# Three recurrent mixers, output projection, gated feed-forward block and final norm

A Trainium2 kernel in Tile, and a series of changes to it. Each change is traced through the code, then its result is given.

The kernel projects 512 tokens through `w_in`, runs an SSD and an mLSTM mixer in chunks of 128 tokens and an LRU mixer over all 512, and stages their results in DRAM for `w_out`. Most products split both fp32 operands into a high and a low `F32R` part and issue three matmuls into one PSUM bank. The gated feed-forward part runs `seven(j)` for 11 column blocks: it forms gate and up from a 2 x 2 block product with seven multiplications, using operand sums in `xs` (pools `vpool` and `xpool`) and weight sums in `s` and `v` (tags `k1` and `k2`). The blocks accumulate in six banks of `ps_ac`, and `swiglu` stores the activations to `at_d` for the down product. The scheduler derives semaphores from reads and writes of tiles, and a tile's slot comes back when its last reader or writer has finished.

## The inputs

The reference program's inputs, by name, type and shape:

~~~text
x: float32 [1, 512, 2048]
norm1_w: float32 [1, 2048]
w_in: float32 [1, 2048, 10272]
ssd_conv_w: float32 [1, 4, 4096]
ssd_conv_b: float32 [1, 4096]
ssd_dt_bias: float32 [1, 32]
ssd_a_log: float32 [1, 32]
ssd_d: float32 [1, 32]
ssd_norm_w: float32 [1, 2048]
lru_conv_w: float32 [1, 4, 1024]
lru_conv_b: float32 [1, 1024]
lru_w_a: float32 [1, 16, 64, 64]
lru_b_a: float32 [1, 1024]
lru_w_x: float32 [1, 16, 64, 64]
lru_b_x: float32 [1, 1024]
lru_lambda: float32 [1, 1024]
ml_conv_w: float32 [1, 4, 1024]
ml_conv_b: float32 [1, 1024]
ml_w_q: float32 [1, 256, 4, 4]
ml_w_k: float32 [1, 256, 4, 4]
ml_w_v: float32 [1, 256, 4, 4]
ml_w_if: float32 [1, 3072, 8]
ml_b_if: float32 [1, 8]
ml_norm_w: float32 [1, 1024]
w_out: float32 [1, 4096, 2048]
norm2_w: float32 [1, 2048]
w_gate_up: float32 [1, 2048, 11264]
w_down: float32 [1, 5632, 2048]
norm_f_w: float32 [2048]
~~~

## The kernel

This version passes the check below. Parts that the changes do not touch are left out, as marked.

~~~python
from contextlib import ExitStack
import numpy as np
import concourse.bass as bass
import concourse.tile as tile
from concourse import mybir
F32 = mybir.dt.float32
F32R = mybir.dt.float32r
AF = mybir.ActivationFunctionType
ALU = mybir.AluOpType
PSUM = bass.MemoryType.PSUM
DRAM = bass.MemoryType.DRAM
P = 128
T = 512
NCH = 4
KD = 16
NF = 44
FB = 4
NB = NF // FB
NG = 8
EPS = 1e-6
BIG = 3.0e38
GELU_C = 0.7978845608028654
V_N1, V_N2, V_NF = 0, 16, 32
V_SCW, V_SCB = 48, 176
V_LCW, V_LCB = 208, 240
V_MCW, V_MCB = 248, 280
V_SN, V_D = 288, 304
V_BA, V_BX, V_LAM, V_MN = 320, 328, 336, 344
NV = 352
LRU_AT = (0, 0, 1, 2, 4, 6)
YA_EARLY = 16
def unit_order():
    o = []
    for g in range(NG):
        o += [("B", g), ("C", g), ("X", 2 * g), ("X", 2 * g + 1), ("Z", 2 * g), ("Z", 2 * g + 1)]
    lru = [[("LG", i), ("LX", i)] for i in range(8)]
    o += sum(lru[:LRU_AT[0]], []) + [("MX", i) for i in range(8)] + sum(lru[LRU_AT[0]:LRU_AT[1]], [])
    for h in range(4):
        o += [("MO", 2 * h), ("MO", 2 * h + 1)] + sum(lru[LRU_AT[1 + h]:LRU_AT[2 + h]], [])
    return o + sum(lru[LRU_AT[5]:], [])
FIRST = dict(Z=0, X=2048, B=4096, C=5120, LG=6176, LX=7200, MX=8224, MO=9248)
C_DT = 6144
UNITS = unit_order()
def trunk(tc, A, out):
# ... lines 45 to 47 left out
    const = ctx.enter_context(tc.tile_pool(name="const", bufs=1))
    wpool = ctx.enter_context(tc.tile_pool(name="wpool", bufs=1))
    dram = ctx.enter_context(tc.tile_pool(name="dram", bufs=1, space=DRAM))
    ps_mm_cm = tc.tile_pool(name="ps_mm", bufs=3, space=PSUM)
    ps_mm = ps_mm_cm.__enter__()
    ps_sm_cm = tc.tile_pool(name="ps_sm", bufs=5, space=PSUM)
    ps_sm = ps_sm_cm.__enter__()
    def bank(name):
        return ps_sm.tile([P, T], F32, name=name, tag="sm")
    def tt(eng, o, a, b, op):
        eng.tensor_tensor(out=o, in0=a, in1=b, op=op)
    def stt(o, a, s, b, op0, op1):
        dve.scalar_tensor_tensor(out=o, in0=a, scalar=s, in1=b, op0=op0, op1=op1)
    def actf(o, a, f, **kw):
        act.activation(out=o, in_=a, func=f, **kw)
    vecs = const.tile([P, NV], F32, name="vecs")
    sync.dma_start(out=vecs, in_=A["vecs"])
    rows = const.tile([36, 4], F32, name="rows")
    cmat = const.tile([P, 2 * P + 36 + 32], F32, name="cmat")
    ident, negmask, sel, sel32 = cmat[:, 0:P], cmat[:, P:2 * P], cmat[:, 2 * P:2 * P + 36], cmat[:, 2 * P + 36:]
    ones = const.tile([P, P], F32, name="ones")
    pool.memset(ones, 1.0)
    one4 = const.tile([P, P], F32, name="one4")
# ... lines 71 to 73 left out
    eps = const.tile([P, 1], F32, name="eps")
    pool.memset(eps, EPS)
    half = const.tile([P, NV], F32, name="half")
    def vc(i, n=1):
        return vecs[:, i:i + n]
    def hv(i, n=1):
        return half[:, i:i + n]
    loaded = {}
    def load(src, h, ahead=False):
        early = isinstance(src, int)
        if early and not ahead and (src, h) in loaded:
            return loaded.pop((src, h))
        r = wpool.tile([P, 8 * P], F32, name="raw", tag="raw", bufs=3)
        s = A["w_in"][src] if early else src
        sync.dma_start(out=r, in_=s[:, h * 8 * P:(h + 1) * 8 * P])
        if ahead:
            loaded[src, h] = r
        return r
    def weights(src):
        parts = []
        for h in range(2):
            r = load(src, h)
            hi = wpool.tile([P, 8 * P], F32R, name="whi", tag="whi", bufs=3)
            lo = wpool.tile([P, 8 * P], F32R, name="wlo", tag="wlo", bufs=3)
            actf(hi, r, AF.Copy)
            tt(dve, lo, r, hi.bitcast(F32), ALU.subtract)
            parts.append((hi, lo))
        return [tuple(x[:, k % 8 * P:(k % 8 + 1) * P] for x in parts[k // 8]) for k in range(16)]
    def product(ps, w, xs, cols=slice(0, T)):
        n = len(w)
        for k in range(n):
            (wh, wl), (xh, xl) = w[k], xs[k]
            pe.matmul(ps, lhsT=wh, rhs=xh[:, cols], start=k == 0, stop=False)
            pe.matmul(ps, lhsT=wh, rhs=xl[:, cols], start=False, stop=False)
            pe.matmul(ps, lhsT=wl, rhs=xh[:, cols], start=False, stop=k == n - 1)
    def unit(src, xs):
        ps = ps_mm.tile([P, T], F32, name="mm", tag="mm")
        product(ps, weights(src), xs)
        return ps
    def split_scaled(pl, x, w, tag):
        hi = pl.tile([P, T], F32R, name=tag + "h", tag=tag + "h")
        lo = pl.tile([P, T], F32R, name=tag + "l", tag=tag + "l")
        actf(hi, x, AF.Copy, scale=w)
        stt(lo, x, w, hi.bitcast(F32), ALU.mult, ALU.subtract)
        return hi, lo
    def split(pl, x, tag):
        hi = pl.tile([P, T], F32R, name=tag + "h", tag=tag + "h")
        lo = pl.tile([P, T], F32R, name=tag + "l", tag=tag + "l")
        actf(hi, x, AF.Copy)
        tt(dve, lo, x, hi.bitcast(F32), ALU.subtract)
        return hi, lo
    def mean_rsqrt(ps, n, pl, tag):
        r = pl.tile([P, n], F32, name=tag, tag=tag, bufs=1)
        actf(r, ps[:, 0:n], AF.Sqrt, scale=1.0 / (KD * P), bias=eps)
        dve.reciprocal(out=r, in_=r)
        return r
    def chunk_cumsum(o, x, n):
        for c in range(NCH):
            s = slice(c * P, (c + 1) * P)
            dve.tensor_tensor_scan(out=o[:, s], data0=ones[0:n, :], data1=x[:, s], initial=0.0,
                                   op0=ALU.mult, op1=ALU.add)
    def log1p_exp_neg(e, n, w, pl, **kw):
        r = pl.tile([n, w], F32, name="l1_r", **kw)
        p = pl.tile([n, w], F32, name="l1_p", **kw)
        r2 = pl.tile([n, w], F32, name="l1_r2", **kw)
# ... lines 139 to 148 left out
    upool_cm = tc.tile_pool(name="upool", bufs=16, reuse_waits="tile")
    upool = upool_cm.__enter__()
    mix_cm = tc.tile_pool(name="mix", bufs=2, reuse_waits="tile")
    mix = mix_cm.__enter__()
    u = []
    with tc.tile_pool(name="start", bufs=1, side="right", reuse_waits="tile") as st:
        wdt = st.tile([P, KD, 32], F32, name="wdt")
# ... lines 156 to 158 left out
        for q in range(4):
            xq = st.tile([P, 4, T], F32, name=f"xq{q}")
# ... lines 161 to 163 left out
            if q < 3:
                load(q, 0, ahead=True)
            if q == 2:
                sync.dma_start(out=rows, in_=A["rows"])
# ... lines 168 to 171 left out
            for k in range(4 * q, 4 * q + 4):
                hi = upool.tile([P, T], F32R, name="uh", tag="uh")
                lo = upool.tile([P, T], F32R, name="ul", tag="ul")
                if k % 2:
                    pool.tensor_scalar(out=hi, in0=xq[:, k % 4], scalar1=vc(V_N1 + k), scalar2=None, op0=ALU.mult)
                else:
                    actf(hi, xq[:, k % 4], AF.Copy, scale=vc(V_N1 + k))
                stt(lo, xq[:, k % 4], vc(V_N1 + k), hi.bitcast(F32), ALU.mult, ALU.subtract)
                u.append((hi, lo))
            sq = st.tile([P, 4, T], F32, name="sqq", tag="sqq", bufs=2)
# ... lines 182 to 184 left out
        part = st.tile([P, T], F32, name="part", tag="part", bufs=2)
        actf(part, ps_q, AF.Copy)
        ps = bank("ps_rs")
        pe.matmul(ps, lhsT=one4, rhs=part, start=True, stop=True)
        rsb = mean_rsqrt(ps, T, upool, "rsb")
        part = st.tile([P, T], F32, name="part", tag="part", bufs=2)
        actf(part, ps_t, AF.Copy)
        ps_t = bank("ps_t2")
        pe.matmul(ps_t[0:32, :], lhsT=sel32, rhs=part, start=True, stop=True)
    dve.tensor_scalar(out=half, in0=vecs, scalar1=0.5, scalar2=None, op0=ALU.mult)
    index = {n: i for i, n in enumerate(UNITS)}
    def project(kind, i):
        return unit(index[kind, i], u)
    def conv(ps, w, b, tile_i, ntiles, silu, dst):
        cin, o = dst
        pool.memset(cin[:, 0:3], 0.0)
        tt(dve, cin[:, 3:3 + T], ps, rsb, ALU.mult)
        v = hv if silu else vc
        a = mix.tile([P, T], F32, name="cacc", tag="cacc") if silu else o
        actf(a, cin[:, 3:3 + T], AF.Identity, scale=v(w + 3 * ntiles + tile_i), bias=v(b + tile_i))
        for j in (2, 1, 0):
            stt(a, cin[:, j:j + T], v(w + j * ntiles + tile_i), a, ALU.mult, ALU.add)
        if silu:
            t = mix.tile([P, T], F32, name="ct", tag="t0")
# ... lines 209 to 211 left out
    def new_cin():
        return mix.tile([P, T + 3], F32, name="cin", tag="cin")
    y_dram = [dram.tile([P, T], F32, name=f"y{i}") for i in range(32)]
    stat_d = dram.tile([NG, T], F32, name="stat_d")
    with tc.tile_pool(name="ssd", bufs=2, side="right", reuse_waits="tile") as sp:
        dx = sp.tile([32, T], F32, name="dx", tag="csb", bufs=7)
        dl = sp.tile([32, T], F32, name="dl", tag="csb", bufs=7)
# ... lines 219 to 224 left out
        an = const.tile([32, 1], F32, name="an")
# ... lines 226 to 228 left out
        cs = sp.tile([32, T], F32, name="cs", tag="csb", bufs=7)
        chunk_cumsum(cs, dx, 32)
        cend = const.tile([32, NCH], F32, name="cend")
        dve.tensor_copy(cend, cs[:, P - 1::P])
        cs_d = dram.tile([32, T], F32, name="cs_d")
        cend_d = dram.tile([32, NCH], F32, name="cend_d")
        sync.dma_start(out=cs_d, in_=cs)
        sync.dma_start(out=cend_d, in_=cend)
        ps = bank("ps_tok")
        for i, src in enumerate((dl, cs)):
            for c in range(NCH):
                o = (i * NCH + c) * 32
                pe.transpose(out=ps[:, o:o + 32], in_=src[:, c * P:(c + 1) * P], identity=ident[0:32, 0:32])
        tok = sp.tile([P, 2, NCH, 32], F32, name="tok", bufs=1)
        dve.tensor_copy(tok.rearrange("p a c h -> p (a c h)"), ps[:, 0:256])
        dt_tok, cs_tok = tok[:, 0], tok[:, 1]
        cend_b = sp.tile([P, 32, NCH], F32, name="cend_b", bufs=1)
        sync.dma_start(out=cend_b.rearrange("p h c -> p (h c)"),
                       in_=cend_d.rearrange("h c -> (h c)").unsqueeze(0).to_broadcast([P, 32 * NCH]))
        wtok = sp.tile([P, NCH, 32], F32, name="wtok", bufs=1)
        tt(dve, wtok, cend_b.rearrange("p h c -> p c h"), cs_tok, ALU.subtract)
        actf(wtok, wtok, AF.Exp)
        tt(dve, wtok, wtok, dt_tok, ALU.mult)
        dec = sp.tile([P, NCH, 32], F32, name="dec", bufs=1)
        actf(dec, cend_b.rearrange("p h c -> p c h"), AF.Exp)
        for g in range(NG):
            bT = conv(project("B", g), V_SCW, V_SCB, 16 + g, 32, True, (new_cin(), sp.tile([P, T], F32, name="bT")))
            cT = conv(project("C", g), V_SCW, V_SCB, 24 + g, 32, True, (new_cin(), sp.tile([P, T], F32, name="cT")))
            xsT = [conv(project("X", 2 * g + j), V_SCW, V_SCB, 2 * g + j, 32, True,
                        (new_cin(), sp.tile([P, T], F32, name="xsT", tag="xsT", bufs=3))) for j in range(2)]
            zs = []
            for j in range(2):
                ps = project("Z", 2 * g + j)
                zh = mix.tile([P, T], F32, name="zh", tag="cacc")
                tt(dve, zh, ps, rsb, ALU.mult)
                z = sp.tile([P, T], F32, name="zs", tag="zs", bufs=3)
# ... lines 265 to 270 left out
            btok = sp.tile([P, NCH, P], F32, name="btok", bufs=1)
            actf(btok.rearrange("p c n -> p (c n)"), ps, AF.Copy)
            ps_s = bank("ps_s")
            for c in range(NCH):
                pe.matmul(ps_s[:, c * P:(c + 1) * P], lhsT=bT[:, c * P:(c + 1) * P],
                          rhs=cT[:, c * P:(c + 1) * P], start=True, stop=True)
            sc = sp.tile([P, T], F32, name="sc", bufs=1)
            actf(sc, ps_s, AF.Copy)
            gsum = None
            for j in range(2):
# ... lines 281 to 284 left out
                xd = sp.tile([P, NCH, P], F32, name="xd")
                xw = sp.tile([P, NCH - 1, P], F32, name="xw")
# ... lines 287 to 292 left out
                for c in range(NCH - 1):
                    pe.matmul(ps[:, c * P:(c + 1) * P], lhsT=btok[:, c, :], rhs=xw[:, c, :], start=True, stop=True)
                hs = sp.tile([P, NCH - 1, P], F32, name="hs", bufs=1)
                dve.tensor_copy(hs[:, 0, :], ps[:, 0:P])
# ... lines 297 to 301 left out
                ecs = sp.tile([P, T], F32, name="ecs")
                ps_d = bank("ps_d")
                es = []
                for i in range(2):
                    h = h0 + i
                    e = sp.tile([P, T], F32, name="csb", tag="csb", bufs=7)
                    sync.dma_start(out=e, in_=cs_d[h:h + 1, :].to_broadcast([P, T]))
                    actf(ecs[i * 64:(i + 1) * 64, :], e[i * 64:(i + 1) * 64, :], AF.Exp)
                    for c in range(NCH):
                        s = slice(c * P, (c + 1) * P)
                        stt(e[:, s], e[:, s], cs_tok[:, c, h:h + 1], negmask, ALU.subtract, ALU.add)
                    actf(e, e, AF.Exp)
                    tt(dve, e, e, sc, ALU.mult)
                    es.append(e)
                for c in range(NCH):
                    s = slice(c * P, (c + 1) * P)
                    for i in range(2):
                        pe.matmul(ps_d[i * 64:(i + 1) * 64, s], lhsT=xd[:, c, i * 64:(i + 1) * 64],
                                  rhs=es[i][:, s], start=True, stop=True)
                ps_o = bank("ps_o")
                for c in range(1, NCH):
                    s = slice(c * P, (c + 1) * P)
                    pe.matmul(ps_o[:, s], lhsT=hs[:, c - 1, :], rhs=cT[:, s], start=True, stop=True)
                y = sp.tile([P, T], F32, name="y")
                stt(y, xsT[j], vc(V_D + 2 * g + j), ps_d, ALU.mult, ALU.add)
                tt(dve, ecs[:, P:], ecs[:, P:], ps_o[:, P:], ALU.mult)
                tt(pool, y[:, P:], y[:, P:], ecs[:, P:], ALU.add)
                tt(pool, y, y, zs[j], ALU.mult)
                sync.dma_start(out=y_dram[2 * g + j], in_=y)
                sq = sp.tile([P, T], F32, name="gsq")
                actf(sq, y, AF.Square, scale=0.5)
                if j == 0:
                    gsum = sq
                else:
                    tt(pool, sq, sq, gsum, ALU.add)
            ps = bank("ps_g")
            for c in range(NCH):
                pe.matmul(ps[32 * c:32 * c + 32, 0:P], lhsT=ones[:, 0:32], rhs=sq[:, c * P:(c + 1) * P],
                          start=True, stop=True)
            gs = sp.tile([P, P], F32, name="gs", bufs=1)
            actf(gs, ps[:, 0:P], AF.Copy)
            sync.dma_start(out=stat_d[g].rearrange("(c t) -> c t", c=NCH), in_=gs[0:P:32, :])
        gst = const.tile([P, 32], F32, name="gst")
# ... lines 345 to 347 left out
        grs_d = dram.tile([NG, T], F32, name="grs_d")
        sync.dma_start(out=grs_d.rearrange("g (a b) -> (g a) b", b=32), in_=gst)
    sp2 = const.tile([P, 2, 8], F32, name="sp2")
    se = const.tile([P, 8], F32, name="se")
# ... lines 352 to 358 left out
    def lru(i):
        ps = project("LG", i)
        ge = mix.tile([P, T], F32, name="ge")
        gv = mix.tile([P, T], F32, name="gv", tag="cacc")
        tt(dve, ge, ps, rsb, ALU.mult)
        actf(gv, ge, AF.Square)
        dve.tensor_scalar(out=gv, in0=gv, scalar1=0.044715, scalar2=1.0, op0=ALU.mult, op1=ALU.add)
        tt(pool, gv, gv, ge, ALU.mult)
        actf(gv, gv, AF.Tanh, scale=GELU_C)
        stt(ge, gv, 1.0, ge, ALU.add, ALU.mult)
        xc = mix.tile([P, T], F32, name="xc", bufs=1)
        conv(project("LX", i), V_LCW, V_LCB, i, 8, False, (new_cin(), xc))
        lbd = mix.tile([P, 2, P], F32, name="lbd", bufs=1)
        sync.dma_start(out=lbd.rearrange("p a b -> p (a b)"), in_=A["lru_bd"][i])
        tr = mix.tile([P, T], F32, name="tr", bufs=1)
        ti = mix.tile([P, T], F32, name="ti", bufs=1)
        for k, (o, b) in enumerate(((tr, V_BA), (ti, V_BX))):
            ps = bank("ps_l")
            pe.matmul(ps, lhsT=lbd[:, k, :], rhs=xc, start=True, stop=True)
            actf(o, ps, AF.Sigmoid, bias=vc(b + i))
        tt(dve, xc, xc, ti, ALU.mult)
        th, q = ti, tr
        a = mix.tile([P, T], F32, name="la", tag="t0")
        m = mix.tile([P, T], F32, name="lm", tag="cacc")
# ... lines 383 to 390 left out
        stt(q, a, 1.0, th, ALU.add, ALU.mult)
        tt(pool, xc, xc, q, ALU.mult)
        hh = mix.tile([P, T], F32, name="hh", tag="cacc")
        dve.tensor_tensor_scan(out=hh, data0=a, data1=xc, initial=0.0, op0=ALU.mult, op1=ALU.add)
# ... lines 395 to 398 left out
    with tc.tile_pool(name="ml", bufs=1, side="right", reuse_waits="tile") as mp:
        mx, mc = [], []
        for i in range(8):
            cin = mp.tile([P, T + 3], F32, name=f"mx{i}")
            o = mp.tile([P, T], F32, name=f"mc{i}")
            conv(project("MX", i), V_MCW, V_MCB, i, 8, True, (cin, o))
            mx.append(cin[:, 3:3 + T])
            mc.append(o)
        for i in range(LRU_AT[0], LRU_AT[1]):
            lru(i)
        wif = mp.tile([P, 3, 8, 4, 8], F32, name="wif", tag="va")
        sync.dma_start(out=wif.rearrange("p a b c d -> p (a b c d)"), in_=A["w_if"])
        w4 = mp.tile([P, 5, 8, 4], F32, name="w4")
# ... lines 412 to 415 left out
        weff = mp.tile([P, 2, 8, 32], F32, name="weff", tag="tot")
        pool.memset(weff, 0.0)
        for n, a in enumerate((0, 2)):
            tt(dve, wif[:, a, :, 0:2], wif[:, a, :, 0:2], wif[:, a, :, 2:4], ALU.add)
# ... lines 420 to 426 left out
        gsum = mp.tile([P, T], F32, name="gsum", tag="w", bufs=9)
        actf(gsum, ps, AF.Copy)
        ps = bank("ps_gs")
        pe.matmul(ps[0:36, :], lhsT=sel, rhs=gsum, start=True, stop=True)
        def row(n):
            return mp.tile([4, T], F32, name=n, tag="w", bufs=9)
        ig, lf, t1 = row("ig"), row("lf"), row("t1")
        actf(ig, ps[0:4, :], AF.Identity, bias=rows[0:4, 2:3])
        actf(lf, ps[32:36, :], AF.Identity, bias=rows[32:36, 2:3])
        stt(t1, lf, -1.0, lf, ALU.mult, ALU.min)
        actf(t1, t1, AF.Exp)
        lp = log1p_exp_neg(t1, 4, T, mp, tag="w", bufs=9)
        stt(lf, lf, 0.0, lp, ALU.min, ALU.subtract)
        bc = t1
        chunk_cumsum(bc, lf, 4)
        G = [row(n) for n in ("a_r", "si_r", "em_r", "pw_r")]
        a_r, si_r, em_r, pw_r = G
        tt(dve, a_r, ig, bc, ALU.subtract)
        R = lp
        m = mp.tile([4, NCH], F32, name="m")
        pool.memset(m, 0.0)
        for c in range(NCH):
            s = slice(c * P, (c + 1) * P)
            last = slice((c + 1) * P - 1, (c + 1) * P)
            dve.tensor_tensor_scan(out=R[:, s], data0=a_r[:, s], data1=a_r[:, s], initial=m[:, c:c + 1],
                                   op0=ALU.max, op1=ALU.max)
            dve.tensor_scalar(out=si_r[:, s], in0=R[:, s], scalar1=m[:, c:c + 1], scalar2=None, op0=ALU.subtract)
            dve.tensor_scalar(out=pw_r[:, s], in0=a_r[:, s], scalar1=R[:, last], scalar2=None, op0=ALU.subtract)
            if c < NCH - 1:
                tt(dve, m[:, c + 1:c + 2], bc[:, last], R[:, last], ALU.add)
        tt(dve, em_r, bc, R, ALU.add)
        actf(si_r, si_r, AF.Exp, scale=-1.0)
        actf(em_r, em_r, AF.Exp, scale=-1.0)
        actf(pw_r, pw_r, AF.Exp)
        R_d = dram.tile([4, T], F32, name="R_d")
        sync.dma_start(out=R_d, in_=R)
        so = mp.tile([4, NCH], F32, name="so")
        dve.tensor_copy(so, si_r[:, P - 1::P])
        so_d = dram.tile([4, NCH], F32, name="so_d")
        sync.dma_start(out=so_d, in_=so)
        sold = mp.tile([P, 4 * NCH], F32, name="sold")
# ... lines 468 to 473 left out
        gt = mp.tile([P, 4, NCH, 4], F32, name="gt")
        dve.tensor_copy(gt.rearrange("p k c h -> p (k c h)"), ps[:, 0:64])
        for h in range(4):
            gates = []
            for e in range(2):
                og = mp.tile([P, T], F32, name="og", tag="og", bufs=2)
# ... lines 480 to 483 left out
            bdv = mp.tile([P, 2, P], F32, name="bdv")
            sync.dma_start(out=bdv.rearrange("p a b -> p (a b)"), in_=A["ml_bdv"][h])
            Rb = mp.tile([P, T], F32, name="Rb", tag="w", bufs=9)
            sync.dma_start(out=Rb, in_=R_d[h:h + 1, :].to_broadcast([P, T]))
            qT, kT, kt = [], [], []
            for e in range(2):
                i = 2 * h + e
                q = mp.tile([P, T], F32, name="qT", tag="w", bufs=9)
                k = mp.tile([P, T], F32, name="kT", tag="w", bufs=9)
                for j in range(4):
                    mcj = mc[i]
                    if j:
                        mcj = mp.tile([P, T], F32, name="mcj", tag="mcj", bufs=3)
                        for c in range(4):
                            sync.dma_start(out=mcj[c::4, :], in_=mc[i][(c + j) % 4::4, :])
                    for o, a in ((q, 0), (k, 1)):
                        w = w4[:, 3 + a, i, j:j + 1]
                        if j == 0:
                            actf(o, mcj, AF.Copy, scale=w)
                        else:
                            stt(o, mcj, w, o, ALU.mult, ALU.add)
                actf(k, k, AF.Copy, scale=1.0 / 16)
# ... lines 506 to 508 left out
                kk = mp.tile([P, NCH - 1, P], F32, name="kt", tag="w", bufs=9)
# ... lines 510 to 513 left out
            va = mp.tile([P, NCH, 258], F32, name="va")
            pool.memset(va[:, :, 256:257], 1.0)
            pool.memset(va[:, :, 257:258], 0.0)
            for c2 in range(2):
                ps = bank("ps_v")
                for c in range(2):
                    for e in range(2):
                        o = (2 * c + e) * P
                        pe.matmul(ps[:, o:o + P], lhsT=mx[2 * h + e][:, (2 * c2 + c) * P:(2 * c2 + c + 1) * P],
                                  rhs=bdv[:, e, :], start=True, stop=True)
                dve.tensor_copy(va[:, 2 * c2:2 * c2 + 2, 0:256], ps.rearrange("p (c d) -> p c d", c=2))
            ps = bank("ps_qk")
# ... lines 526 to 529 left out
            for c in range(NCH):
                s = slice(c * P, (c + 1) * P)
                stt(Rb[:, s], Rb[:, s], gt[:, 0, c, h:h + 1], negmask, ALU.subtract, ALU.subtract)
            actf(Rb, Rb, AF.Exp, scale=-1.0)
            tt(dve, Rb, Rb, ps, ALU.mult)
            tot = mp.tile([P, NCH, 258], F32, name="tot")
            st = None
            for c in range(NCH):
                s = slice(c * P, (c + 1) * P)
                ps = bank("ps_n")
                pe.matmul(ps[:, 0:258], lhsT=Rb[:, s], rhs=va[:, c, :], start=True, stop=True)
                if c == 0:
                    actf(tot[:, 0, :], ps[:, 0:258], AF.Copy)
                else:
                    ps2 = bank("ps_i")
                    for e in range(2):
# ... lines 546 to 548 left out
                if c < NCH - 1:
                    vw = mp.tile([P, 258], F32, name="vw", tag="vw", bufs=1)
                    pool.tensor_scalar(out=vw, in0=va[:, c, :], scalar1=gt[:, 3, c, h:h + 1], scalar2=None, op0=ALU.mult)
                    new = []
                    for e in range(2):
                        ps = bank("ps_c")
                        pe.matmul(ps[:, 0:258], lhsT=kt[e][:, c, :], rhs=vw, start=True, stop=True)
                        cn = mp.tile([P, 258], F32, name="cn", tag="cn", bufs=4)
                        if c == 0:
                            dve.tensor_copy(cn, ps[:, 0:258])
                        else:
                            stt(cn, st[e], sold[:, h * NCH + c:h * NCH + c + 1], ps[:, 0:258], ALU.mult, ALU.add)
                        new.append(cn)
                    st = new
            den = tot[:, :, 256:257].rearrange("p c o -> p (c o)")
            d1 = mp.tile([P, NCH], F32, name="d1", tag="d1", bufs=2)
            stt(d1, den, -1.0, den, ALU.mult, ALU.max)
            tt(dve, d1, d1, gt[:, 2, :, h], ALU.max)
            ri = mp.tile([P, NCH], F32, name="ri", tag="ri", bufs=2)
            dve.reciprocal(out=ri, in_=d1)
            mv = mp.tile([P, NCH, 2], F32, name="mv", tag="mv", bufs=2)
            for c in range(NCH):
                bst = mp.tile([P, 6], F32, name="bst", tag="bst", bufs=2)
                dve.bn_stats(out=bst, in_=tot[:, c, 0:256])
                dve.bn_aggr(out=mv[:, c, :], in_=bst)
            sd = mp.tile([P, NCH], F32, name="sd", tag="sd", bufs=2)
# ... lines 575 to 579 left out
            for c in range(NCH):
                dve.tensor_scalar(out=tot[:, c, 0:256], in0=tot[:, c, 0:256], scalar1=mv[:, c, 0:1],
                                  scalar2=sd[:, c:c + 1], op0=ALU.subtract, op1=ALU.mult)
            for e in range(2):
                i = 2 * h + e
# ... lines 585 to 592 left out
    h_d = [dram.tile([P, KD * P], F32, name=f"h{t}") for t in range(4)]
    vpool_cm = tc.tile_pool(name="vpool", bufs=32, side="right", reuse_waits="tile")
    vpool = vpool_cm.__enter__()
    def vtile(dt, name):
        return vpool.tile([P, T], dt, name=name, tag="v")
    def split_into(x, make):
        hi, lo = make(F32R, "vh"), make(F32R, "vl")
        actf(hi, x, AF.Copy)
        tt(dve, lo, x, hi.bitcast(F32), ALU.subtract)
        return hi, lo
    ga_cm = tc.tile_pool(name="ga", bufs=2, side="right", reuse_waits="tile")
    ga = ga_cm.__enter__()
    ya, gb = [], []
    def ssd_half(k):
        if k % 2 == 0:
            gb.append(ga.tile([P, T], F32, name="gb"))
            sync.dma_start(out=gb[-1], in_=grs_d[k // 2:k // 2 + 1, :].to_broadcast([P, T]))
        yt = ga.tile([P, T], F32, name="yt", bufs=3)
        sync.dma_start(out=yt, in_=y_dram[k])
        stt(yt, yt, hv(V_SN + k), gb[-1], ALU.mult, ALU.mult)
        ya.append(split_into(yt, vtile))
    for k in range(YA_EARLY):
        ssd_half(k)
# ... lines 616 to 623 left out
    ps_ac = ctx.enter_context(tc.tile_pool(name="ps_ac", bufs=6, space=PSUM))
    ps_tp = ctx.enter_context(tc.tile_pool(name="ps_tp", bufs=2, space=PSUM))
    def acc_bank():
        return ps_ac.tile([P, T], F32, name="ac", tag="ac")
    def raw_tile(src):
        r = wpool.tile([P, 2 * T], F32, name="raw", tag="raw", bufs=3)
        sync.dma_start(out=r, in_=src)
        return r
    def halves(r):
        hi = wpool.tile([P, 2 * T], F32R, name="whi", tag="whi", bufs=3)
        lo = wpool.tile([P, 2 * T], F32R, name="wlo", tag="wlo", bufs=3)
        actf(hi, r, AF.Copy)
        tt(dve, lo, r, hi.bitcast(F32), ALU.subtract)
        return [(hi[:, j * T:(j + 1) * T], lo[:, j * T:(j + 1) * T]) for j in range(2)]
    def three(ps, x, w, first, last, more=False):
        (xh, xl), (wh, wl) = x, w
        pe.matmul(ps, lhsT=xh, rhs=wh, start=first, stop=False, skip_group_check=more)
        pe.matmul(ps, lhsT=xh, rhs=wl, start=False, stop=False, skip_group_check=more)
        pe.matmul(ps, lhsT=xl, rhs=wh, start=False, stop=last, skip_group_check=more)
    def all_tokens(srcs, x):
        ps = [acc_bank() for _ in range(4)]
        for n, src in enumerate(srcs):
            w = halves(raw_tile(src))
            for j in range(2):
                for t in range(4):
                    three(ps[t], x(2 * n + j, t), w[j], n + j == 0, n == len(srcs) - 1 and j == 1)
        return ps
    def token_tile(xs):
        return lambda k, t: tuple(v[:, t * P:(t + 1) * P] for v in xs[k])
    with tc.tile_pool(name="wo", bufs=2, reuse_waits="tile") as wo:
        for mb in range(4):
            cols = slice(mb * T, (mb + 1) * T)
            ps = all_tokens([A["w_out"][0, mb, n] for n in range(8)], token_tile(ya))
            for t in range(4):
                xt = wo.tile([P, T], F32, name="hx", tag="hx", bufs=4)
# ... lines 659 to 662 left out
        for k in range(KD):
            yt = wo.tile([P, T], F32, name="yt")
            sync.dma_start(out=yt, in_=y_dram[16 + k])
            yb.append(split(upool, yt, "u"))
        ft = {}
        xs = {}
        stats = const.tile([P, 4, 4, 6], F32, name="stats")
        def put(i, q, a, x, make):
            xs[i, q, a] = split_into(x, make)
        for mb in range(4):
            cols = slice(mb * T, (mb + 1) * T)
            ps = all_tokens([A["w_out"][1, mb, n] for n in range(8)], token_tile(yb))
            for t in range(4):
                xt = wo.tile([P, T], F32, name="hx", tag="hx", bufs=4)
# ... lines 677 to 680 left out
                tp = ps_tp.tile([P, T], F32, name="tp", tag="tp")
                for d in range(4):
                    pe.transpose(out=tp[:, d * P:(d + 1) * P], in_=xt[:, d * P:(d + 1) * P], identity=ident)
                f = vtile(F32, "ft")
                tt(dve, f.rearrange("p (d t) -> p d t", d=4), tp.rearrange("p (d t) -> p d t", d=4),
                   vc(V_N2 + 4 * mb, 4).unsqueeze(2).to_broadcast([P, 4, P]), ALU.mult)
                ft[t, mb] = f
            if mb < 2:
                for a in range(2):
                    put(1, mb, a, ft[a, mb], vtile)
                    s3 = wo.tile([P, T], F32, name="s3")
                    tt(dve, s3, ft[a, mb], ft[a + 2, mb], ALU.subtract)
                    put(7, mb, a, s3, vtile)
    upool_cm.__exit__(None, None, None)
    xpool_cm = tc.tile_pool(name="xpool", bufs=25, reuse_waits="tile")
    xpool = xpool_cm.__enter__()
    def xtile(dt, name):
        return xpool.tile([P, T], dt, name=name, tag="x")
    for i in (5, 6, 3):
        for q in range(2):
            for a in range(2):
                f11, f12, f21, f22 = ft[a, q], ft[a, q + 2], ft[a + 2, q], ft[a + 2, q + 2]
                if i == 5:
                    tt(dve, f21, f22, f21, ALU.subtract)
                    put(5, q, a, f21, xtile)
                elif i == 6:
                    stt(f11, f21, -1.0, f11, ALU.mult, ALU.subtract)
                    put(6, q, a, f11, xtile)
                else:
                    stt(f11, f11, -1.0, f12, ALU.mult, ALU.subtract)
                    put(3, q, a, f11, xtile)
    for i, n in ((2, 0), (4, 2)):
        for q in range(2):
            for a in range(2):
                whole = (i, q, a) != (4, 1, 1)
                put(i, q, a, ft[a + n, q + 2], lambda dt, n, w=whole: (vtile if w or n == "vl" else xtile)(dt, n))
    mv = const.tile([P, 4, 2], F32, name="mv")
    for t in range(4):
        dve.bn_aggr(out=mv[:, t, :], in_=stats[:, t].rearrange("p a b -> p (a b)"))
    def rms(mv, n, name):
        r = const.tile([P, n], F32, name=name)
        tt(dve, r, mv[:, :, 0], mv[:, :, 0], ALU.mult)
        tt(dve, r, r, mv[:, :, 1], ALU.add)
        actf(r, r, AF.Sqrt, bias=eps)
        dve.reciprocal(out=r, in_=r)
        return r
    rs = rms(mv, 4, "rs")
    rsh = const.tile([P, 4], F32, name="rsh")
    dve.tensor_scalar(out=rsh, in0=rs, scalar1=0.5, scalar2=None, op0=ALU.mult)
    rs2 = const.tile([P, 4], F32, name="rs2")
    stt(rs2, rs, -1.0, rsh, ALU.mult, ALU.mult)
    at_d = [dram.tile([4, P, T], F32, name=f"at{j}") for j in range(NB)]
    with tc.tile_pool(name="gu", bufs=2, reuse_waits="tile") as gu:
        def wk(src, tag):
            r = gu.tile([P, 2 * T], F32, name=tag, tag=tag, bufs=4)
            sync.dma_start(out=r, in_=src)
            return r
        def seven(j):
            def src(quad, n):
                return A["w_gu"][j, quad, n]
            def block(i, ps, tiles, first=True):
                for n in range(4):
                    w = halves(tiles(n))
                    for k in range(2):
                        for a in range(2):
                            d = 2 * (n % 2) + k
                            x = tuple(v[:, d * P:(d + 1) * P] for v in xs[i, n // 2, a])
                            three(ps[a], x, w[k], first and n + k == 0, n == 3 and k == 1, more=not first)
            def save(ps, name):
                o = [gu.tile([P, T], F32, name=name, tag=name) for _ in range(2)]
                for a in range(2):
                    actf(o[a], ps[a], AF.Copy)
                return o
            def swiglu(t, g, u):
                e = gu.tile([P, T], F32, name="e", tag="e", bufs=3)
                actf(e, g, AF.Tanh, scale=rsh[:, t:t + 1])
                stt(e, e, 1.0, g, ALU.add, ALU.mult)
                stt(u, e, rs2[:, t:t + 1], u, ALU.mult, ALU.mult)
                tp = ps_tp.tile([P, T], F32, name="tp", tag="tp")
                for f in range(4):
                    pe.transpose(out=tp[:, f * P:(f + 1) * P], in_=u[:, f * P:(f + 1) * P], identity=ident)
                e = gu.tile([P, T], F32, name="e", tag="e", bufs=3)
                actf(e, tp, AF.Copy)
                sync.dma_start(out=at_d[j][t], in_=e)
            def more(tiles, quad):
                for n in range(4):
                    pool.dma_start(out=tiles[n], in_=src(quad, n), accum_op=ALU.add)
            b1, b2, b3 = ([acc_bank() for _ in range(2)] for _ in range(3))
            s = [wk(src(0, n), "k1") for n in range(4)]
            block(1, b1, lambda n: s[n])
            r1 = save(b1, "r1")
            more(s, 1)
            block(5, b2, lambda n: s[n])
            r5 = save(b2, "r5")
            v = [wk(src(3, n), "k2") for n in range(4)]
            more(s, 3)
            block(6, b1, lambda n: s[n], first=False)
            r2 = save(b1, "r2")
            block(3, b2, lambda n: v[n], first=False)
            for a in range(2):
                tt(dve, r2[a], r2[a], b2[a], ALU.add)
            more(s, 2)
            more(v, 1)
            block(7, b1, lambda n: v[n], first=False)
            for a in range(2):
                tt(dve, r5[a], r5[a], b1[a], ALU.add)
            block(2, b3, lambda n: raw_tile(src(2, n)))
            for a in range(2):
                tt(dve, r1[a], r1[a], b3[a], ALU.add)
                swiglu(a, r1[a], r2[a])
            block(4, b1, lambda n: s[n], first=False)
            for a in range(2):
                swiglu(a + 2, b1[a], r5[a])
        for j in range(NB):
            seven(j)
    xpool_cm.__exit__(None, None, None)
    vpool_cm.__exit__(None, None, None)
    with tc.tile_pool(name="dn", bufs=1, reuse_waits="tile") as dn:
        h = []
        for t in range(4):
            ht = dn.tile([P, KD * P], F32, name=f"hf{t}")
            sync.dma_start(out=ht, in_=h_d[t])
            h.append(ht)
        nf = dn.tile([P, KD * P], F32, name="nf")
        sync.dma_start(out=nf, in_=A["norm_f"].to_broadcast([P, KD * P]))
        stats = dn.tile([P, 4, 4, 6], F32, name="stats")
        for js in (range(0, 6), range(6, NB)):
            acts = {}
            for j in js:
                for t in range(4):
                    e = dn.tile([P, T], F32, name="ae", bufs=3)
                    sync.dma_start(out=e, in_=at_d[j][t])
                    acts[j, t] = split_into(e, lambda dt, name: dn.tile([P, T], dt, name=name, tag="a", bufs=54))
            def act_of(k, t):
                f = k % 4
                return tuple(v[:, f * P:(f + 1) * P] for v in acts[js[0] + k // 4, t])
# ... lines 817 to 823 left out
        for t in range(4):
            mv = dn.tile([P, 1, 2], F32, name=f"mv{t}")
# ... lines 826 to 830 left out
def tiles_of(w):
    n_p, n_m = w.shape[0] // P, w.shape[1] // P
    return np.ascontiguousarray(w.reshape(n_p, P, n_m, P).transpose(2, 1, 0, 3).reshape(n_m, P, n_p * P))
def moving(w):
    n_k, n_m = w.shape[0] // (2 * P), w.shape[1] // T
    return np.ascontiguousarray(w.reshape(n_k, 2, P, n_m, T).transpose(3, 0, 2, 1, 4)).reshape(n_m, n_k, P, 2 * T)
def columns(v):
    return np.asarray(v).reshape(-1, P).T
def blocks(w, n):
    c = w.shape[1]
    per = P // c
    o = np.zeros((w.shape[0] // per, P, P), w.dtype)
    for i in range(per):
        o[:, i * c:(i + 1) * c, i * c:(i + 1) * c] = w[i::per]
    assert o.shape[0] == n
    return o
def pack(x, norm1_w, w_in, ssd_conv_w, ssd_conv_b, ssd_dt_bias, ssd_a_log, ssd_d, ssd_norm_w,
# ... lines 848 to 878 left out
    a["cmat"] = np.concatenate([np.eye(P), tri, sel, np.tile(np.eye(32), (4, 1))], axis=1).astype(np.float32)
# ... lines 880 to 889 left out
def kernel(**inputs):
    import concourse.bacc as bacc
    from concourse.bass_utils import run_bass_kernel_spmd as run
    a = pack(**{k: np.asarray(v) for k, v in inputs.items()})
    nc = bacc.Bacc("TRN2", target_bir_lowering=False, num_devices=1)
    A = {n: nc.dram_tensor("in_" + n, v.shape, mybir.dt.from_np(v.dtype), kind="ExternalInput").ap()
         for n, v in a.items()}
    out = nc.dram_tensor("out_0_dram", (4, P, KD * P), F32, kind="ExternalOutput").ap()
    with tile.TileContext(nc, schedule_with_timeline_sim=True) as tc:
        trunk(tc, A, out)
    r = run(nc, [{"in_" + n: v for n, v in a.items()}], core_ids=[0])
    return r.results[0]["out_0_dram"].reshape(1, T, KD * P)
~~~

## The check

Each version is built for the chip and then run in the instruction-level simulator with its race detector on. The run must end, and the outputs must be finite and agree with the reference within bounds. A version can fail by a data race (a PSUM bank conflict among them), a semaphore race, a deadlock, NaN or inf, wrong values, a read of memory that it has not written, or a refusal by the build. The simulator fills memory that was never written with NaN and refuses most reads of bytes that still belong to an earlier tile. Tile gives a tile its slot at its first write; tiles of one tag take their slots in the order in which the code first writes them, while other ready work may be reordered; a deadlock over slots is found when the kernel is built.

## Change 1, to the kernel above

~~~diff
--- before.py
+++ after.py
@@ -701,19 +701,18 @@
             for a in range(2):
                 f11, f12, f21, f22 = ft[a, q], ft[a, q + 2], ft[a + 2, q], ft[a + 2, q + 2]
                 if i == 5:
-                    tt(dve, f21, f22, f21, ALU.subtract)
+                    tt(dve, f21, f21, f22, ALU.add)
                     put(5, q, a, f21, xtile)
                 elif i == 6:
-                    stt(f11, f21, -1.0, f11, ALU.mult, ALU.subtract)
+                    tt(dve, f11, f21, f11, ALU.subtract)
                     put(6, q, a, f11, xtile)
                 else:
-                    stt(f11, f11, -1.0, f12, ALU.mult, ALU.subtract)
+                    tt(dve, f11, f12, f11, ALU.subtract)
                     put(3, q, a, f11, xtile)
     for i, n in ((2, 0), (4, 2)):
         for q in range(2):
             for a in range(2):
-                whole = (i, q, a) != (4, 1, 1)
-                put(i, q, a, ft[a + n, q + 2], lambda dt, n, w=whole: (vtile if w or n == "vl" else xtile)(dt, n))
+                put(i, q, a, ft[a + n, q + 2], vtile if i == 2 else (vtile if (q, a) != (1, 1) else xtile))
     mv = const.tile([P, 4, 2], F32, name="mv")
     for t in range(4):
         dve.bn_aggr(out=mv[:, t, :], in_=stats[:, t].rearrange("p a b -> p (a b)"))
@@ -728,7 +727,7 @@
     rsh = const.tile([P, 4], F32, name="rsh")
     dve.tensor_scalar(out=rsh, in0=rs, scalar1=0.5, scalar2=None, op0=ALU.mult)
     rs2 = const.tile([P, 4], F32, name="rs2")
-    stt(rs2, rs, -1.0, rsh, ALU.mult, ALU.mult)
+    tt(dve, rs2, rs, rsh, ALU.mult)
     at_d = [dram.tile([4, P, T], F32, name=f"at{j}") for j in range(NB)]
     with tc.tile_pool(name="gu", bufs=2, reuse_waits="tile") as gu:
         def wk(src, tag):
@@ -738,14 +737,14 @@
         def seven(j):
             def src(quad, n):
                 return A["w_gu"][j, quad, n]
-            def block(i, ps, tiles, first=True):
+            def block(i, ps, tiles, first=True, last=True):
                 for n in range(4):
                     w = halves(tiles(n))
                     for k in range(2):
                         for a in range(2):
                             d = 2 * (n % 2) + k
                             x = tuple(v[:, d * P:(d + 1) * P] for v in xs[i, n // 2, a])
-                            three(ps[a], x, w[k], first and n + k == 0, n == 3 and k == 1, more=not first)
+                            three(ps[a], x, w[k], first and n + k == 0, last and n == 3 and k == 1)
             def save(ps, name):
                 o = [gu.tile([P, T], F32, name=name, tag=name) for _ in range(2)]
                 for a in range(2):
@@ -762,33 +761,41 @@
                 e = gu.tile([P, T], F32, name="e", tag="e", bufs=3)
                 actf(e, tp, AF.Copy)
                 sync.dma_start(out=at_d[j][t], in_=e)
-            def more(tiles, quad):
-                for n in range(4):
-                    pool.dma_start(out=tiles[n], in_=src(quad, n), accum_op=ALU.add)
             b1, b2, b3 = ([acc_bank() for _ in range(2)] for _ in range(3))
             s = [wk(src(0, n), "k1") for n in range(4)]
-            block(1, b1, lambda n: s[n])
+            block(1, b1, lambda n: s[n], last=False)
             r1 = save(b1, "r1")
-            more(s, 1)
-            block(5, b2, lambda n: s[n])
+            def t1(n):
+                w = raw_tile(src(1, n))
+                tt(dve, s[n], w, s[n], ALU.subtract)
+                return s[n]
+            block(5, b2, t1, last=False)
             r5 = save(b2, "r5")
             v = [wk(src(3, n), "k2") for n in range(4)]
-            more(s, 3)
-            block(6, b1, lambda n: s[n], first=False)
+            def t2(n):
+                tt(dve, s[n], v[n], s[n], ALU.subtract)
+                return s[n]
+            block(6, b1, t2, first=False, last=False)
             r2 = save(b1, "r2")
             block(3, b2, lambda n: v[n], first=False)
             for a in range(2):
                 tt(dve, r2[a], r2[a], b2[a], ALU.add)
-            more(s, 2)
-            more(v, 1)
-            block(7, b1, lambda n: v[n], first=False)
+            def t3(n):
+                w = raw_tile(src(1, n))
+                tt(dve, w, v[n], w, ALU.subtract)
+                return w
+            block(7, b1, t3, first=False, last=False)
             for a in range(2):
                 tt(dve, r5[a], r5[a], b1[a], ALU.add)
-            block(2, b3, lambda n: raw_tile(src(2, n)))
+            v2 = [wk(src(2, n), "k2") for n in range(4)]
+            block(2, b3, lambda n: v2[n])
             for a in range(2):
                 tt(dve, r1[a], r1[a], b3[a], ALU.add)
                 swiglu(a, r1[a], r2[a])
-            block(4, b1, lambda n: s[n], first=False)
+            def t4(n):
+                tt(dve, v2[n], v2[n], s[n], ALU.subtract)
+                return v2[n]
+            block(4, b1, t4, first=False)
             for a in range(2):
                 swiglu(a + 2, b1[a], r5[a])
         for j in range(NB):
~~~

The change rebuilds the combinations in `xs` and the weights in `seven` with vector subtractions instead of accumulating DMAs, flips `rs2`'s sign, drops `skip_group_check` and moves tiles between `vtile` and `xtile`. Two things are to be checked: whether every tile that `put` draws through `xtile` finds one of `xpool`'s 25 slots, and whether `save` may read `b1` and `b2` while their accumulation groups stay open.

The loop `for i in (5, 6, 3):` calls `put` for two `q` and two `a`, and `split_into` makes two tiles per call: 3 x 2 x 2 x 2 = 24 of tag `x`. Case (4, 1, 1) now sends both its tiles to `xtile`, so 26 tiles want 25 slots. Its `vh` takes the last; its `vl` needs one back.

All 25 holders are read in each of 11 `seven(j)` calls. In `seven(0)`, block 4 on `b1[1]` needs that `vl`, so `swiglu(a + 2, b1[a], r5[a])` with `a` = 1 keeps one of two `r5` slots. `seven(1)` wants both, so its save of `b2[1]` stops, and block 3 on `b2[1]` behind it. Tag `whi` has three slots: the last two `whi` tiles of block 4 in `seven(0)` wait for that `vl`, and the first of block 3 in `seven(1)` waits for `b2[1]`. `whi` tiles are first written in code order, so no later `halves` runs. `seven(10)` never reads, and no `x` slot returns.

`save` reads after `last=False` blocks. The Trainium skill (PSUM — Partial Sum Buffer) allows a synchronised read inside a group, and the tracked dependencies supply the synchronisation. On the hardware that place holds; the build deadlocks on `x`.

Verdict: it deadlocks.

Result: the version deadlocked.

~~~text
DeadlockException: Deadlock detected!
Tile vl_10790 (needed by I-10792, InstTensorTensor from kernel.py::58) is waiting for a slot of tag 'x' of pool 'xpool' (bufs=25); all of that tag's slots are held by vh_10702, vh_10707, vh_10712, vh_10717, vh_10722, vh_10727, vh_10732, vh_10737, vh_10742, vh_10747, vh_10752, vh_10757, vh_10789, vl_10703, vl_10708, vl_10713, vl_10718, vl_10723, vl_10728, vl_10733, vl_10738, vl_10743, vl_10748, vl_10753, vl_10758.
Tile k1_11979 (needed by I-11980, InstDMACopy from kernel.py::735) is waiting for a slot of tag 'k1' (without tag= or offset=, a tile's tag is its name) of pool 'gu' (bufs=4); all of that tag's slots are held by k1_11403, k1_11405, k1_11407, k1_11409.
[cut]
~~~

## Change 2, to the kernel above

~~~diff
--- before.py
+++ after.py
@@ -728,7 +728,7 @@
     rsh = const.tile([P, 4], F32, name="rsh")
     dve.tensor_scalar(out=rsh, in0=rs, scalar1=0.5, scalar2=None, op0=ALU.mult)
     rs2 = const.tile([P, 4], F32, name="rs2")
-    stt(rs2, rs, -1.0, rsh, ALU.mult, ALU.mult)
+    tt(dve, rs2, rs, rsh, ALU.mult)
     at_d = [dram.tile([4, P, T], F32, name=f"at{j}") for j in range(NB)]
     with tc.tile_pool(name="gu", bufs=2, reuse_waits="tile") as gu:
         def wk(src, tag):
@@ -779,12 +779,15 @@
             block(3, b2, lambda n: v[n], first=False)
             for a in range(2):
                 tt(dve, r2[a], r2[a], b2[a], ALU.add)
-            more(s, 2)
-            more(v, 1)
-            block(7, b1, lambda n: v[n], first=False)
+            def t3(n):
+                w = raw_tile(src(1, n))
+                tt(dve, w, v[n], w, ALU.subtract)
+                return w
+            block(7, b1, t3, first=False)
             for a in range(2):
                 tt(dve, r5[a], r5[a], b1[a], ALU.add)
-            block(2, b3, lambda n: raw_tile(src(2, n)))
+            v2 = [wk(src(2, n), "k2") for n in range(4)]
+            block(2, b3, lambda n: v2[n])
             for a in range(2):
                 tt(dve, r1[a], r1[a], b3[a], ALU.add)
                 swiglu(a, r1[a], r2[a])
~~~

The change makes `rs2` positive, forms block 7's weights by subtraction in `t3` in place of the last accumulating DMAs, and loads quadrant 2 into `v2` for block 2. Two things are to be checked: whether `s` holds the weight combination that block 4 needs when it is read, and whether the signs of `t3` and `rs2` agree with the combinations left as they were.

Write Q0 to Q3 for `src(0, n)` to `src(3, n)`. `s` starts as Q0, and `more(s, 1)` and `more(s, 3)` make it Q0+Q1+Q3; the diff deletes `more(s, 2)`. Block 4 multiplies `s` by `xs[4]` = f22 and has to supply f22·Q2 for the gate f21·Q0 + f22·Q2 of token tiles 2 and 3. No Q2 is in `s`, so that term is missing.

`v` is Q3, so `t3` yields Q3-Q1, while block 6 still carries +Q1. Block 7 therefore leaves an extra -2(f11-f21)·Q1 in `b1` and `r5`. Blocks 1, 6, 5 and 3 are untouched and sum in `r2` to -(f11·Q1 + f12·Q3). The factor -1.0 in `rs2` cancelled that minus sign; `tt(dve, rs2, rs, rsh, ALU.mult)` does not.

The sign is met first: `swiglu(a, r1[a], r2[a])` stores tiles 0 and 1 before block 4 and uses nothing from block 7 or block 4. Its gate f11·Q0 + f12·Q2 is right and its up factor is negated, so tokens 0 to 255 enter the down product with the opposite sign.

Verdict: it gives wrong values.

Result: the version gave wrong values.

~~~text
output 0 (1, 512, 2048): relative error 1.672e+00 (under 2e-2 is asked for); farthest at (0, 73, 311): 14.933979988098145 for -13.79561996459961
~~~

## Change 3, to the kernel above

~~~diff
--- before.py
+++ after.py
@@ -728,7 +728,7 @@
     rsh = const.tile([P, 4], F32, name="rsh")
     dve.tensor_scalar(out=rsh, in0=rs, scalar1=0.5, scalar2=None, op0=ALU.mult)
     rs2 = const.tile([P, 4], F32, name="rs2")
-    stt(rs2, rs, -1.0, rsh, ALU.mult, ALU.mult)
+    tt(dve, rs2, rs, rsh, ALU.mult)
     at_d = [dram.tile([4, P, T], F32, name=f"at{j}") for j in range(NB)]
     with tc.tile_pool(name="gu", bufs=2, reuse_waits="tile") as gu:
         def wk(src, tag):
@@ -762,33 +762,41 @@
                 e = gu.tile([P, T], F32, name="e", tag="e", bufs=3)
                 actf(e, tp, AF.Copy)
                 sync.dma_start(out=at_d[j][t], in_=e)
-            def more(tiles, quad):
-                for n in range(4):
-                    pool.dma_start(out=tiles[n], in_=src(quad, n), accum_op=ALU.add)
             b1, b2, b3 = ([acc_bank() for _ in range(2)] for _ in range(3))
             s = [wk(src(0, n), "k1") for n in range(4)]
             block(1, b1, lambda n: s[n])
             r1 = save(b1, "r1")
-            more(s, 1)
-            block(5, b2, lambda n: s[n])
+            def t1(n):
+                w = raw_tile(src(1, n))
+                tt(dve, s[n], w, s[n], ALU.subtract)
+                return s[n]
+            block(5, b2, t1)
             r5 = save(b2, "r5")
             v = [wk(src(3, n), "k2") for n in range(4)]
-            more(s, 3)
-            block(6, b1, lambda n: s[n], first=False)
+            def t2(n):
+                tt(dve, s[n], v[n], s[n], ALU.subtract)
+                return s[n]
+            block(6, b1, t2, first=False)
             r2 = save(b1, "r2")
             block(3, b2, lambda n: v[n], first=False)
             for a in range(2):
                 tt(dve, r2[a], r2[a], b2[a], ALU.add)
-            more(s, 2)
-            more(v, 1)
-            block(7, b1, lambda n: v[n], first=False)
+            def t3(n):
+                w = raw_tile(src(1, n))
+                tt(dve, w, v[n], w, ALU.subtract)
+                return w
+            block(7, b1, t3, first=False)
             for a in range(2):
                 tt(dve, r5[a], r5[a], b1[a], ALU.add)
-            block(2, b3, lambda n: raw_tile(src(2, n)))
+            v2 = [wk(src(2, n), "k2") for n in range(4)]
+            block(2, b3, lambda n: v2[n])
             for a in range(2):
                 tt(dve, r1[a], r1[a], b3[a], ALU.add)
                 swiglu(a, r1[a], r2[a])
-            block(4, b1, lambda n: s[n], first=False)
+            def t4(n):
+                tt(dve, v2[n], v2[n], s[n], ALU.subtract)
+                return v2[n]
+            block(4, b1, t4, first=False)
             for a in range(2):
                 swiglu(a + 2, b1[a], r5[a])
         for j in range(NB):
~~~

The change replaces the accumulating DMAs in `seven` with vector subtractions in `t1` to `t4`, loads quadrant 2 into `v2`, and makes `rs2` positive. Two things are to be checked: whether `xs[5]`, `xs[6]` and `xs[3]`, as built from `ft`, pair in sign with the new weights, and whether the `k2` slots of `v` are free of readers when `v2` is loaded into them.

Write Q0 to Q3 for `src(0, n)` to `src(3, n)`. `tt(dve, f21, f22, f21, ALU.subtract)` leaves `xs[5]` = f22-f21, and the two `stt` lines leave `xs[6]` = f21-f22-f11 and `xs[3]` = f11-f12-f21+f22. The new weights are Q1-Q0 for block 5, T = Q3-Q1+Q0 for block 6, Q3 for block 3, Q3-Q1 for block 7 and Q2-T for block 4.

Blocks 1, 6, 7 and 4 sum in `b1` to f21·Q0 + f22·Q2 - 2·f22·T. The gate of token tiles 2 and 3 is f21·Q0 + f22·Q2, so 2·f22·T is in excess: `xs[6]` holds -f22 where T needs +f22. `r2` becomes f11·Q1 - f12·Q3 + 2(f22-f21)(Q1-Q0) in place of f11·Q1 + f12·Q3, so tiles 0 and 1 are wrong as well.

The four `k2` slots are held by `v` until its readers finish: `t2`, the `halves` of block 3, and `t3`. A load of `v2[n]` waits for such a release, and none of these readers needs `v2`. That place holds; the values are wrong.

Verdict: it gives wrong values.

Result: the version gave wrong values.

~~~text
output 0 (1, 512, 2048): relative error 1.486e+00 (under 2e-2 is asked for); farthest at (0, 424, 1102): 11.237534523010254 for -15.406593322753906
~~~

## Change 4, to the kernel above

~~~diff
--- before.py
+++ after.py
@@ -701,13 +701,13 @@
             for a in range(2):
                 f11, f12, f21, f22 = ft[a, q], ft[a, q + 2], ft[a + 2, q], ft[a + 2, q + 2]
                 if i == 5:
-                    tt(dve, f21, f22, f21, ALU.subtract)
+                    tt(dve, f21, f21, f22, ALU.add)
                     put(5, q, a, f21, xtile)
                 elif i == 6:
-                    stt(f11, f21, -1.0, f11, ALU.mult, ALU.subtract)
+                    tt(dve, f11, f21, f11, ALU.subtract)
                     put(6, q, a, f11, xtile)
                 else:
-                    stt(f11, f11, -1.0, f12, ALU.mult, ALU.subtract)
+                    tt(dve, f11, f12, f11, ALU.subtract)
                     put(3, q, a, f11, xtile)
     for i, n in ((2, 0), (4, 2)):
         for q in range(2):
@@ -728,7 +728,7 @@
     rsh = const.tile([P, 4], F32, name="rsh")
     dve.tensor_scalar(out=rsh, in0=rs, scalar1=0.5, scalar2=None, op0=ALU.mult)
     rs2 = const.tile([P, 4], F32, name="rs2")
-    stt(rs2, rs, -1.0, rsh, ALU.mult, ALU.mult)
+    tt(dve, rs2, rs, rsh, ALU.mult)
     at_d = [dram.tile([4, P, T], F32, name=f"at{j}") for j in range(NB)]
     with tc.tile_pool(name="gu", bufs=2, reuse_waits="tile") as gu:
         def wk(src, tag):
@@ -762,33 +762,41 @@
                 e = gu.tile([P, T], F32, name="e", tag="e", bufs=3)
                 actf(e, tp, AF.Copy)
                 sync.dma_start(out=at_d[j][t], in_=e)
-            def more(tiles, quad):
-                for n in range(4):
-                    pool.dma_start(out=tiles[n], in_=src(quad, n), accum_op=ALU.add)
             b1, b2, b3 = ([acc_bank() for _ in range(2)] for _ in range(3))
             s = [wk(src(0, n), "k1") for n in range(4)]
             block(1, b1, lambda n: s[n])
             r1 = save(b1, "r1")
-            more(s, 1)
-            block(5, b2, lambda n: s[n])
+            def t1(n):
+                w = raw_tile(src(1, n))
+                tt(dve, s[n], w, s[n], ALU.subtract)
+                return s[n]
+            block(5, b2, t1)
             r5 = save(b2, "r5")
             v = [wk(src(3, n), "k2") for n in range(4)]
-            more(s, 3)
-            block(6, b1, lambda n: s[n], first=False)
+            def t2(n):
+                tt(dve, s[n], v[n], s[n], ALU.subtract)
+                return s[n]
+            block(6, b1, t2, first=False)
             r2 = save(b1, "r2")
             block(3, b2, lambda n: v[n], first=False)
             for a in range(2):
                 tt(dve, r2[a], r2[a], b2[a], ALU.add)
-            more(s, 2)
-            more(v, 1)
-            block(7, b1, lambda n: v[n], first=False)
+            def t3(n):
+                w = raw_tile(src(1, n))
+                tt(dve, w, v[n], w, ALU.subtract)
+                return w
+            block(7, b1, t3, first=False)
             for a in range(2):
                 tt(dve, r5[a], r5[a], b1[a], ALU.add)
-            block(2, b3, lambda n: raw_tile(src(2, n)))
+            v2 = [wk(src(2, n), "k2") for n in range(4)]
+            block(2, b3, lambda n: v2[n])
             for a in range(2):
                 tt(dve, r1[a], r1[a], b3[a], ALU.add)
                 swiglu(a, r1[a], r2[a])
-            block(4, b1, lambda n: s[n], first=False)
+            def t4(n):
+                tt(dve, v2[n], v2[n], s[n], ALU.subtract)
+                return v2[n]
+            block(4, b1, t4, first=False)
             for a in range(2):
                 swiglu(a + 2, b1[a], r5[a])
         for j in range(NB):
~~~

The change rebuilds `xs[5]`, `xs[6]` and `xs[3]` with new signs, replaces the accumulating DMAs in `seven` with vector subtractions, and makes `rs2` positive. Two things are to be checked: whether the seven products still sum to the gate and up values under the stored signs of `ft` and `w_gu`, and whether `v2` can take the `k2` slots of `v` without a deadlock or an early overwrite.

Write Q0 to Q3 for `src(0, n)` to `src(3, n)`. The operands are `xs[5]` = f21+f22, `xs[6]` = f21+f22-f11, `xs[3]` = f11+f12-f21-f22 and `xs[7]` = f11-f21. The weights are Q1-Q0, T = Q3-Q1+Q0, Q3 and Q3-Q1, then Q2-T for block 4. Blocks 1, 6 and 7 give `b1` = f21·Q0 + f22·T, and block 4 turns it into f21·Q0 + f22·Q2.

`r5` adds block 5 to the earlier `b1` and gives f21·Q1 + f22·Q3; `r2` gives f11·Q1 + f12·Q3; `r1` gives f11·Q0 + f12·Q2. The kernel had the same gates and both up values negated, with -1.0 in `rs2`. Both signs are now positive, so the product in `swiglu` is unchanged.

`v` fills the four `k2` slots. Its readers, `t2`, block 3 and `t3`, all precede the `v2` loads and need nothing from them, so each slot comes back and no circle forms. Block 2 reads `v2[n]` before `t4` overwrites it, an order the tracked dependency keeps. The next call's `v` waits for block 4's reads of `v2`.

Verdict: it passes the check.

Result: the version passed the check.

## Change 5, to the kernel above

~~~diff
--- before.py
+++ after.py
@@ -701,13 +701,13 @@
             for a in range(2):
                 f11, f12, f21, f22 = ft[a, q], ft[a, q + 2], ft[a + 2, q], ft[a + 2, q + 2]
                 if i == 5:
-                    tt(dve, f21, f22, f21, ALU.subtract)
+                    tt(dve, f21, f21, f22, ALU.add)
                     put(5, q, a, f21, xtile)
                 elif i == 6:
-                    stt(f11, f21, -1.0, f11, ALU.mult, ALU.subtract)
+                    tt(dve, f11, f21, f11, ALU.subtract)
                     put(6, q, a, f11, xtile)
                 else:
-                    stt(f11, f11, -1.0, f12, ALU.mult, ALU.subtract)
+                    tt(dve, f11, f12, f11, ALU.subtract)
                     put(3, q, a, f11, xtile)
     for i, n in ((2, 0), (4, 2)):
         for q in range(2):
~~~

The change computes the operands for `xs[5]`, `xs[6]` and `xs[3]` with plain additions and subtractions of the `ft` tiles, leaving `seven` and `rs2` as they are. Two things are to be checked: whether these combinations pair in sign with the sums that `more` leaves in `s` and `v`, and whether each in-place update of `f21` and `f11` keeps the value that the next one reads.

Write Q0 to Q3 for `src(0, n)` to `src(3, n)`. `more` only adds, so `s` is Q0+Q1 at block 5, S = Q0+Q1+Q3 at block 6 and S+Q2 at block 4; `v` is Q3 at block 3 and Q1+Q3 at block 7. The operands become `xs[5]` = f21+f22, `xs[6]` = f21+f22-f11 and `xs[3]` = f11+f12-f21-f22.

Blocks 1, 6 and 7 sum in `b1` to f21·Q0 + f22·S, and block 4 adds f22·(S+Q2). The gate of token tiles 2 and 3 comes out as f21·Q0 + f22·Q2 + 2·f22·S; block 4's sum needs -f22 in `xs[6]` to cancel S. `r2` becomes -f11·Q1 + f12·Q3 + 2(f21+f22)(Q0+Q1), where the negative `rs2` needs -(f11·Q1 + f12·Q3).

The outer loop over `i` finishes all four `f21` updates before `i == 6` reads them, and all four `f11` updates before the last pass. `put(1, mb, a, ft[a, mb], vtile)` and `s3` read the originals earlier, and the loop does not write f12 or f22. The in-place updates hold; the sums are wrong.

Verdict: it gives wrong values.

Result: the version gave wrong values.

~~~text
output 0 (1, 512, 2048): relative error 1.486e+00 (under 2e-2 is asked for); farthest at (0, 317, 129): -7.919449806213379 for 15.288215637207031
~~~

## Change 6, on top of change 4

~~~diff
--- before.py
+++ after.py
@@ -793,10 +793,7 @@
             for a in range(2):
                 tt(dve, r1[a], r1[a], b3[a], ALU.add)
                 swiglu(a, r1[a], r2[a])
-            def t4(n):
-                tt(dve, v2[n], v2[n], s[n], ALU.subtract)
-                return v2[n]
-            block(4, b1, t4, first=False)
+            block(4, b1, lambda n: s[n], first=False)
             for a in range(2):
                 swiglu(a + 2, b1[a], r5[a])
         for j in range(NB):
~~~

The change removes `t4`, which subtracted `s` from `v2`, and hands `s` directly to block 4 as its weights. Two things are to be checked: whether `s` at that point holds the quadrant combination and sign that block 4's product must add to `b1`, and whether `s` keeps its contents and its `k1` slots until block 4 has read all four tiles.

Write Q0 to Q3 for `src(0, n)` to `src(3, n)`. `t1` leaves Q1-Q0 in `s`, and `t2` then writes T = Q3-Q1+Q0 there; nothing writes `s` after that. With `xs[6]` = f21+f22-f11 and `xs[7]` = f11-f21, blocks 1, 6 and 7 leave f21·Q0 + f22·T in `b1`.

Block 4 multiplies `xs[4]` = f22. In the version it starts from, the weight was Q2-T, which removed f22·T and added f22·Q2. The weight is now T itself, so `b1` ends as f21·Q0 + 2·f22·T. The term f22·Q2 is gone, and the up columns Q1 and Q3 sit in the gate. `swiglu(a + 2, b1[a], r5[a])` takes this as its gate for token tiles 2 and 3, tokens 256 to 511; `r5`, `r1` and `r2` were finished without block 4 and stay right.

The four `k1` slots stay with `s` until the `halves` of block 4 has read each tile, and the next call's `s` loads wait for those releases. The contents therefore survive, but they are the wrong combination.

Verdict: it gives wrong values.

Result: the version gave wrong values.

~~~text
output 0 (1, 512, 2048): relative error 7.742e-01 (under 2e-2 is asked for); farthest at (0, 321, 349): 6.706629276275635 for -8.39936351776123
~~~
